# A change to a kernel

A Trainium2 kernel in raw Bass. Each change is traced through the code before it is run; then its result is given, and at the end why.

## The inputs

From the reference program:

~~~python
D_MODEL = 1024
BATCH = 1
SEQ = 256
DEPTH = 1
DEC_BATCH = 8
DEC_SEQ = 8
PAST_LEN = 1024
PAGE_SIZE = 128
HEAD_DIM = 64
NSA_HEADS = D_MODEL // 128
NSA_KV_GROUPS = 2
NSA_REP = NSA_HEADS // NSA_KV_GROUPS
CMP_BLOCK = 32
CMP_STRIDE = 16
CMP_HIDDEN = 2 * HEAD_DIM
SEL_BLOCK = 64
N_SEL = 16
WINDOW = 512
DIFF_HEADS = D_MODEL // 256
DIFF_DV = 2 * HEAD_DIM
ROT_DIM = HEAD_DIM // 4
ROPE_THETA = 500000.0
N_EXPERTS = 32
TOP_K = 4
D_FF = D_MODEL
SWIGLU_LIMIT = 7.0
SWIGLU_ALPHA = 1.702
RMS_EPS = 1e-5
Q_BLOCK = 128
SEL_Q_BLOCK = 32
EXPERT_BLOCK = 128
FORCE_BONUS = 1e4
SCALE = HEAD_DIM ** -0.5
Q_NSA_W = NSA_HEADS * HEAD_DIM
KV_NSA_W = 2 * NSA_KV_GROUPS * HEAD_DIM
GATE_NSA_W = 3 * NSA_HEADS
Q_DIFF_W = DIFF_HEADS * 2 * HEAD_DIM
V_DIFF_W = DIFF_HEADS * DIFF_DV
IN_COLS = Q_NSA_W + 3 * KV_NSA_W + GATE_NSA_W + 2 * Q_DIFF_W + V_DIFF_W + 2 * D_MODEL
kernel_name = 'nsa_diffattn_gated_moe_step'
~~~

The reference program's inputs, by name, type and shape:

~~~text
x_prompt: float32 [1, 256, 1024]
x_sample: float32 [8, 8, 1024]
cache_cmp_kv: float32 [1, 80, 128, 2, 2, 64]
cache_sel_kv: float32 [1, 80, 128, 2, 2, 64]
state_win_kv: float32 [1, 8, 512, 2, 2, 64]
cache_diff_k: float32 [1, 80, 128, 4, 2, 64]
cache_diff_v: float32 [1, 80, 128, 4, 128]
page_table: int32 [8, 8]
norm_mix: float32 [1, 1024]
w_in: float32 [1, 1024, 4888]
cmp_pe: float32 [1, 2, 32, 64]
w_cmp1: float32 [1, 2, 2048, 128]
w_cmp2: float32 [1, 2, 128, 64]
diff_lambda: float32 [1, 4, 64]
diff_subln: float32 [1, 128]
w_br_nsa: float32 [1, 512, 1024]
w_br_diff: float32 [1, 512, 1024]
w_out: float32 [1, 1024, 1024]
norm_ffn: float32 [1, 1024]
w_router: float32 [1, 1024, 32]
b_router: float32 [1, 32]
w_gate_up: float32 [1, 32, 1024, 2048]
b_gate_up: float32 [1, 32, 2048]
w_down: float32 [1, 32, 1024, 1024]
b_down: float32 [1, 32, 1024]
norm_final: float32 [1024]
~~~

## The kernel

This version passes the check below. Parts that the changes do not touch are left out, as marked.

~~~python
import numpy as np
import concourse.bass as bass
from concourse import mybir
from contextlib import ExitStack
F32 = mybir.dt.float32
BF16 = mybir.dt.bfloat16
I32 = mybir.dt.int32
U32 = mybir.dt.uint32
ALU = mybir.AluOpType
ACT = mybir.ActivationFunctionType
AX = mybir.AxisListType.X
D = 1024
KD = D // 128
SEQ = 256
NB, NT = 8, 8
NS = NB * NT
NTOK = SEQ + NS
ROWS = (128, 128, NS)
PAST, PAGE = 1024, 128
# ... lines 20 to 22 left out
HD = 64
SCALE = HD ** -0.5
EPS = 1e-5
CB, CS = 32, 16
NCP = (SEQ - CB) // CS + 1
NCC = (PAST + NT - CB) // CS + 1
SB = 64
NE, TOPK, DFF = 32, 4, 1024
LIM, ALPHA = 7.0, 1.702
LAMBDA0 = 0.8 - 0.6 * 1.0
NEG = -1e30
THETA = 500000.0
CHUNKS = ((0, 512), (512, 512), (1024, 280), (1304, 512), (1816, 512), (2328, 512),
          (2840, 512), (3352, 512), (3864, 512), (4376, 512))
P_CMP, P_SEL, P_WIN, P_GN, P_KD, P_VD, PW = 0, 256, 512, 768, 792, 1304, 1816
# ... lines 38 to 40 left out
def shape_constants():
    f = np.float32
    p = np.arange(128)
    tok = np.stack([p, 128 + p, PAST + p % NT])
    half = HD // 8
    inv = (f(THETA) ** (-np.arange(half, dtype=f) / f(half))).astype(f)
    ang = tok.astype(f)[:, :, None] * inv
# ... lines 48 to 55 stand in the diff
    a["cos"] = cos.transpose(1, 0, 2).reshape(128, -1)
    a["sin"] = sin.transpose(1, 0, 2).reshape(128, -1)
    kb, kt = np.arange(NS) // NT, np.arange(NS) % NT
    t = p % NT
    nsa = np.full((128, NB // 2, NS), NEG)
    for i in range(NB // 2):
        b = 2 * i + p // 64
        nsa[:, i] = np.where((kb[None] == b[:, None]) & (kt[None] <= t[:, None]), 0, NEG)
    a["newn"] = nsa.reshape(128, -1)
    dif = np.full((128, NB, NS), NEG)
    for b in range(NB):
        dif[:, b] = np.where((kb[None] == b) & (kt[None] <= t[:, None]), 0, NEG)
# ... lines 68 to 70 left out
    row, col = p[:, None], p[None]
    own = (row // 32 == col // 32) & (col % 32 < NT)
# ... lines 73 to 89 left out
    for group in (a, d):
        at, where = 0, {}
# ... lines 92 to 96 left out
class Steps:
    def __init__(self, eng, own, primed=()):
        self.eng, self.default, self.base, self.last = eng, own, {}, None
        self.n = {s.name: 1 for s in primed}
    def __call__(self, ins, sem=None):
        sem = sem or self.default
        self.n[sem.name] = self.n.get(sem.name, 0) + 1
        ins.then_inc(sem, 1)
        self.last = (sem, self.n[sem.name])
    def own(self):
        sem, n = self.last
        self.eng.wait_ge(sem, self.base.get(sem.name, 0) + n)
    def enter(self, i, per):
        self.start, self.per = dict(self.n), per
        self.base = {s: i * k for s, k in per.items()}
# ... lines 112 to 117 left out
        self.base, self.last = {}, None
def build(nc, io, const_a, at_a, const_b, at_b):
    ctx = ExitStack()
    with ctx:
        sem = lambda name: ctx.enter_context(nc.semaphore(name))
        arena = ctx.enter_context(nc.sbuf_tensor("arena", [128, 53200], F32))
        PS = ctx.enter_context(nc.psum_tensor("PS", [128, 8 * 512], F32))
        def at(off, *dims):
            n = int(np.prod(dims))
            v = arena[:, off:off + n]
            if len(dims) == 2:
                return v.rearrange("p (a b) -> p a b", b=dims[1])
            if len(dims) == 3:
                return v.rearrange("p (a b c) -> p a b c", b=dims[1], c=dims[2])
            if len(dims) == 4:
                return v.rearrange("p (a b c d) -> p a b c d", b=dims[1], c=dims[2], d=dims[3])
            return v
        def bank(k, n=512, off=0):
            return PS[:, 512 * k + off:512 * k + off + n]
# ... lines 137 to 143 left out
        hrows = at(18432, 3, 256)
        cmpT = at(18432, 4, 2, CS // 2, PAST // CS)
        kdT = at(18432, 4, PAST)
        xnT = at(22528, KD, NTOK)
        ropet = [at(25088 + 384 * k, 384) for k in range(4)]
# ... lines 149 to 156 stand in the diff
        winT, selT = at(31232, 2, WIN), at(32256, 2, PAST)
        proj = at(34304, 3, PW)
        onT, odT = at(39752, 4, NTOK), at(41032, 4, NTOK)
        cst = at(42312, const_a.shape[1])
        o = 42312 + const_a.shape[1]
        def alloc(*dims):
            nonlocal o
            o += int(np.prod(dims))
# ... lines 165 to 170 stand in the diff
        hid = alloc(2, 2, 126)
        kcT, vc = alloc(2, NCC), alloc(2, 128)
        pcT, w2 = alloc(2, 2, SEQ // 2), alloc(2, 64)
        gmix, sg, hb, peT = alloc(KD), alloc(1), alloc(2), alloc(CB)
        ssq, lam, lv = alloc(8), alloc(8), alloc(4)
        gates, gS = alloc(3, 24), alloc(NB // 2, 3)
        mx, nmx, sm, cf = alloc(2, 4), alloc(2, 4), alloc(4, 4), alloc(2, 4)
        dl, peraw = alloc(256), alloc(128)
        osm, onrm, odn = alloc(128), alloc(128), alloc(2, 128)
        pgs, mass, imp, dropm = alloc(NCC + 1), alloc(14, 4), alloc(14), alloc(14)
        smx, primer = alloc(8), alloc(16)
        zero = alloc(256)
        ptab = alloc(NB * NPAGE)[0:1, :].bitcast(I32)
        def const(name, *dims):
            off, n = at_a[name]
            return at(42312 + off, *(dims or (n,)))
        ident = const("ident")
# ... lines 188 to 193 left out
        def load(eng, name, dst, src, **kw):
            if name not in loaded:
                loaded[name] = [sem("load_" + name), 0]
            loaded[name][1] += 16
            eng.dma_start(dst, src, **kw).then_inc(loaded[name][0], 16)
        def arrived(eng, name):
            eng.wait_ge(loaded[name][0], loaded[name][1])
# ... lines 201 to 203 left out
        tp_full = sem("tp_full")
        tp_out = [sem("tp_out_act"), sem("tp_out_dve")]
# ... lines 206 to 209 left out
        squares = sem("squares")
        xn_stored = sem("xn_stored")
        xn_ready = sem("xn_ready")
        zeroed = sem("zeroed")
        roped = sem("roped")
# ... lines 215 to 222 stand in the diff
        def chunk_at(j):
            return {6: at(10240, KD, 512), 7: at(14336, KD, 512), 9: at(18432, KD, 512)}.get(j, wslot[CHUNK_SLOT[j]])
# ... lines 225 to 243 stand in the diff
                eng.wait_ge(sems[1], (n + 1) // 2)
        def pe_projection(pe, pairs, first, xnT=xnT):
            for n, (j0, j1) in enumerate(pairs):
                q = first + n
                for s, j in enumerate((j0, j1)):
# ... lines 249 to 274 left out
        l_tp, l_out = sem("l_tp"), [sem("l_out_act"), sem("l_out_dve")]
# ... lines 276 to 304 left out
        def sync_attention(sp, early):
# ... lines 306 to 308 left out
            def cmp_pages(i, first=False):
                for b in range(2):
                    for k in range(4):
                        for h in range(2):
# ... lines 313 to 315 left out
                            for q in range(2):
                                sp.dma_start(cmp_raw[64 * h:64 * h + 64, 4 * b + k].rearrange("p (m q d) -> p q m d", m=4, q=2)[:, q],
                                             cmp_d[bass.ds(pg, 1)].rearrange("a (p q) (m d) -> (a p) q m d", q=2, m=4)[:, q]).then_inc(cmp_in[2 * b + k // 2], 16)
            def sel_win_pages(i, first=False):
                for b in range(2):
                    for k in range(2):
                        for h in range(4):
# ... lines 323 to 325 left out
                            sp.dma_start(sel_raw[:, b, 4 * k + h], sel_d[bass.ds(pg, 1)].rearrange("a p n -> (a p) n")).then_inc(sel_in[2 * b + k], 16)
                for b in range(2):
                    sp.dma_start(win_raw[:, b], win_d[bass.ds(2 * i + b, 1)].rearrange("a (s p) n -> p (a s) n", p=128)).then_inc(win_in[b], 16)
            def dk_pages(i, b, first=False):
                for pg in range(NPAGE):
# ... lines 331 to 333 left out
                    sp.dma_start(dk_raw[:, pg], kd_d[bass.ds(page, 1)].rearrange("a p n -> (a p) n")).then_inc(dk_in[pg // 4], 16)
# ... lines 335 to 347 left out
        def pool_attention(pool, st):
            vd_d = io["cache_diff_v"][0].rearrange("n p h e -> n p (h e)")
            def values_in(i, b, first=False):
                for pg in range(NPAGE):
# ... lines 352 to 354 left out
                    pool.dma_start(dv_raw[b][pg], vd_d[bass.ds(page, 1)].rearrange("a p n -> (a p) n")).then_inc(dv_in[2 * b + pg // 4], 16)
            def queries_of(i, first=False):
                if not first:
                    past(pool, l_sc, i * 3)
                for src, dst in ((bd_raw, cur_raw), (bd_rot, cur_rot), (bd_dif, cur_dif)):
                    nc.gpsimd.tensor_copy(dst, src[:, bass.ds(2 * i, 2), :]).then_inc(l_cur, 1)
# ... lines 361 to 365 left out
            pool.wait_ge(tp_full, G_END)
# ... lines 367 to 373 left out
        def pe_attention(pe):
            out_done(pe, G_END - 1)
            with pe.Fori(0, PAIRS_OF_SEQ) as i:
                def tp(n, items, order=ident):
                    if n >= 2:
                        past(pe, l_out[n % 2], i * (L_TP // 2) + n // 2)
                    else:
                        past(pe, l_out[n % 2], i * (L_TP // 2))
                    for src, col in items:
                        r, c = src.shape[0], src.free_size()
                        last = nc.tensor.transpose(bank(n % 2)[0:c, col:col + r], src, order[0:r, 0:r])
                    last.then_inc(l_tp, 1)
                def keys_t(b):
                    for pg in range(NPAGE):
# ... lines 388 to 390 left out
                        if b == 1 and pg == 4:
                            pe.wait_ge(l_pn, i + 1)
                            nc.tensor.matmul(bank(2)[:, 0:NCC], const("rsum"), pn, start=True, stop=True).then_inc(l_grp, 1)
# ... lines 394 to 478 left out
                for br, n, j0 in ((1, NPAGE, 0), (2, WIN // PAGE, J_WIN), (0, 0, 0)):
                    raw = sel_raw if br == 1 else win_raw
                    for j in range(n + 1):
                        for b in range(2):
                            for g in range(2):
# ... lines 484 to 488 left out
                                elif br:
                                    base = (P_SEL if br == 1 else P_WIN) + 128 + 64 * g
# ... lines 491 to 502 left out
        def l_evac(eng, st, i, n, which, copy):
# ... lines 504 to 517 left out
            elif n < 8 or G_KD[1] <= n < G_KD[1] + 8:
# ... lines 519 to 525 left out
                st(copy(kdT[:, :, 128 * pg:128 * pg + 128], s4), l_out[which])
            elif G_P <= n < G_P + 3:
                if n < G_P + 2:
                    past(eng, l_pv, i * 3 + 1)
                j = {0: 0, 1: 4, 2: J_WIN}[n - G_P]
                st(copy(ptl[:, j:j + 4, :], s4), l_out[which])
            elif n == G_P + 3:
# ... lines 533 to 543 stand in the diff
                    s = src[:, 128 * b:128 * b + 128].rearrange("p (h x) -> p h x", h=4)[:, :, 0:NT]
                    st(nc.vector.tensor_scalar(d, s, sg, None, ALU.mult), l_out[which] if b else None)
            else:
                b = 0 if n < G_PD[1] else 1
                k = n - G_PD[b]
                past(eng, l_pv, i * 3 + 2 * b)
                if k < 2:
                    st(copy(ptl[:, 4 * k:4 * k + 4, :], s4), l_out[which])
                else:
                    st(copy(ptl[0:NS, J_NEW, :], src[0:NS, 0:128]), l_out[which])
        pn = alloc(NCC)
# ... lines 555 to 557 left out
        def act_attention(act, st):
            copy = lambda d, s: nc.scalar.activation(d, s, ACT.Copy)
            before, st = st, Steps(act, l_act, primed)
            with act.Fori(0, PAIRS_OF_SEQ) as i:
# ... lines 562 to 573 left out
                for c in range(2):
                    ins = nc.scalar.activation(hid[:, c], bank(2)[:, 4 * NCC * c:4 * NCC * (c + 1)].rearrange("p (g n) -> p g n", g=2),
# ... lines 576 to 593 left out
        def dve_attention(dve, st):
# ... lines 595 to 597 left out
            with dve.Fori(0, PAIRS_OF_SEQ) as i:
# ... lines 599 to 610 left out
                def dif_norm(b):
                    st(V.reciprocal(lcf[:, 3 + b:4 + b], lsum[:, 3 + b:4 + b]))
                    past(dve, l_pv, i * 3 + 1 + 2 * b)
                    st.own()
                    st(V.tensor_scalar(onrm, pv_dif, lcf[:, 3 + b:4 + b], None, ALU.mult), l_pv_out)
                    st(V.memset(lcf[:, 7:8], 0.0), l_on)
                    dve.wait_ge(l_join, i * 2 + b + 1)
                    st(V.tensor_copy(osq[:, b], joined), l_osq)
# ... lines 619 to 703 left out
        br_n, br_d = at(10240, 4, D), at(14336, 4, D)
# ... lines 705 to 777 left out
        def block_weights(eng, e, s, u):
            role, j = s // 4, s % 4
            dst, arrival = wring[role][:, 2 * j:2 * j + 2, :], e_in[s]
            if role < 2:
                src = wgu[e, :, 2 * j:2 * j + 2, D * role:D * role + D]
            else:
                src = wdn[e, :, j // 2, 2 * (j % 2):2 * (j % 2) + 2, :]
                if u:
                    dst, arrival = wdown2[j], e2_in[j]
            if not isinstance(e, int):
                src = src.rearrange("a p k n -> (a p) k n")
            eng.dma_start(dst, src).then_inc(arrival, 16)
        GATE_UP, DOWN = range(8), range(8, 12)
        def sync_merge(sp):
            def gate_chunk(j):
                c0, w = CHUNKS[j]
                sp.dma_start(chunk_at(j), w_in[:, :, c0:c0 + w]).then_inc(w_arrived[CHUNK_SLOT[j]], 16)
# ... lines 795 to 799 left out
            load(sp, "xn5", xnT5.rearrange("p k n -> p (k n)"), xn_dram)
# ... lines 801 to 803 left out
            past(sp, l_out[1], PAIRS_OF_SEQ * L_TP // 2)
            load(sp, "late", cstb, io["const_b"])
            load(sp, "late", gffn, io["norm_ffn"].rearrange("a (p k) -> p (a k)", k=KD))
            load(sp, "late", wr, io["w_router"][0].rearrange("(p k) e -> p k e", k=KD))
            load(sp, "late", rb, io["b_router"].to_broadcast([128, NE]))
            load(sp, "late", nfin, io["norm_final"].rearrange("(a n) -> a n", a=1).to_broadcast([128, D]))
            for s in range(3):
# ... lines 811 to 817 stand in the diff
                load(sp, "late", x5[0:ROWS[t], t, :], x_rows[t])
            load(sp, "wout", w_out, io["w_out"][0].rearrange("(k p) n -> p k n", p=128))
            sp.wait_ge(br_full, 5)
            for s in GATE_UP:
# ... lines 822 to 851 left out
        def pool_moe(pool, st):
# ... lines 853 to 855 left out
            def bias_rows(u, b):
                G.tensor_copy(bsel[u][0:96], b.to_broadcast([96, BS])).then_inc(bias_row[u], 1)
# ... lines 858 to 866 left out
        def pe_merge(pe):
            def tp(n, items):
                if n >= 2:
                    pe.wait_ge(m_out[n % 2], n // 2)
                for src, col in items:
                    r, c = src.shape[0], src.free_size()
                    last = nc.tensor.transpose(bank(n % 2)[0:c, col:col + r], src, ident[0:r, 0:r])
                last.then_inc(m_tp, 1)
# ... lines 875 to 925 left out
            mask = lambda t: msk16[0:ROWS[t], NE * t:NE * t + NE]
# ... lines 927 to 936 left out
            nc.tensor.matmul(bank(4)[:, 0:NE], nb[0:NE], dispatch_const("before")[0:NE], start=True, stop=True)
# ... lines 938 to 1026 left out
            def last_pair(i):
# ... lines 1028 to 1036 left out
                nc.tensor.transpose(bank(0)[:, 0:128], hg[:, 0:128], ident).then_inc(x_tp, 1)
# ... lines 1038 to 1060 left out
        def act_merge(act, st):
# ... lines 1062 to 1095 left out
            def picked_out(p):
                act.wait_ge(pick_full, p + 1)
                past(act, x_tp, p)
                for h in range(2):
                    A(hg[:, 512 * h:512 * h + 512], bank(h), ACT.Copy).then_inc(hg_ready, 1)
# ... lines 1101 to 1105 left out
            with act.Fori(0, more + NE // 2) as i:
                for u in range(2):
                    act.wait_ge(g1_ready, i * 2 + (u + 1))
                    A(sg1, g1, ACT.Sigmoid, scale=ALPHA).then_inc(sg_ready, 1)
# ... lines 1110 to 1113 left out
                    A(aT[u], bank(1 + 2 * u).rearrange("p (k n) -> p k n", k=4), ACT.Copy).then_inc(a_out, 1)
                    past(act, yb_full, i * 2 + (u + 1))
                    A(ypair[64 * u:64 * u + 64, 0:512], bank(6 + u)[0:64], ACT.Copy)
                    A(ypair[64 * u:64 * u + 64, 512:D], bank(6 + u)[64:128], ACT.Copy).then_inc(y_ready, 1)
# ... lines 1118 to 1121 left out
            def root(t):
                r = ROWS[t]
                act.wait_ge(var8, t + 1)
                st(A(ssf[0:r, 3 + t:4 + t], ssf[0:r, 3 + t:4 + t], ACT.Sqrt), root8)
# ... lines 1126 to 1128 left out
        def dve_merge(dve, st):
# ... lines 1130 to 1215 left out
            def steps_over(out, src, ge):
                cmp = ALU.is_ge if ge else ALU.is_gt
# ... lines 1218 to 1338 left out
        def _(sp):
            def store(dst, src):
                nonlocal n_stored
                n_stored += 16
                sp.dma_start(dst, src).then_inc(stored, 16)
            def load_chunk(j):
                c0, w, slot = *CHUNKS[j], CHUNK_SLOT[j]
                sp.dma_start(chunk_at(j)[:, :, 0:w], w_in[:, :, c0:c0 + w]).then_inc(w_arrived[slot], 16)
# ... lines 1347 to 1360 left out
            sp.dma_start(xn_dram, xnT.rearrange("p k n -> p (k n)")).then_inc(xn_stored, 16)
# ... lines 1362 to 1370 left out
            sp.wait_ge(gates_ready, 1)
# ... lines 1372 to 1394 left out
            for b in range(NB):
                for h in range(8):
                    load(sp, "gS", gS[64 * (b % 2) + 8 * h:64 * (b % 2) + 8 * h + 8, b // 2, :],
                         gate_dram[NT * b:NT * b + NT, 3 * h:3 * h + 3])
            sync_attention(sp, False)
        @block.gpsimd
        def _(pool):
            st = Steps(pool, pool_own)
            for v in (bd_raw, bd_rot, bd_dif, proj[64:128, 2], qraw[64:128, 2], qrot[64:128, 2], qdif[64:128, 2]):
                st(nc.gpsimd.memset(v, 0.0))
                st.own()
            nc.gpsimd.memset(zero, 0.0).then_inc(zeroed, 1)
# ... lines 1407 to 1412 stand in the diff
            def tp(n, items):
                if n >= 2:
                    pe.wait_ge(tp_out[n % 2], n // 2)
                for src, col in items:
                    r, c = src.shape[0], src.free_size()
                    last = nc.tensor.transpose(bank(n % 2)[0:c, col:col + r], src, ident[0:r, 0:r])
                last.then_inc(tp_full, 1)
            arrived(pe, "const")
# ... lines 1421 to 1429 left out
            for n, (t, what) in enumerate(qk_groups):
# ... lines 1431 to 1434 left out
                pe.wait_ge(roped, {"raw": 0, "rot": 1, "dif": 4, "kd": 5, "kc": 3}[what])
                src = {"raw": qraw[0:r, t], "rot": qrot[0:r, t], "dif": qdif[0:r, t], "kd": proj[0:r, t, P_KD:P_KD + 512]}
                if what == "kc":
                    cols = [P_SEL, P_WIN] + ([P_CMP, P_CMP + 128] if t < 2 else [])
                    tp(G_QK + n, [(proj[0:r, t, c:c + 128], r * k) for k, c in enumerate(cols)])
                else:
                    tp(G_QK + n, [(src[what][:, 128 * k:128 * k + 128], r * k) for k in range(4)])
# ... lines 1442 to 1486 stand in the diff
                    for k, rows in enumerate((pcT[:, c, 0, l:l + CS // 2 * (NCP - 1) + 1:CS // 2],
                                              pcT[:, c, 1, l:l + CS // 2 * (NCP - 1) + 1:CS // 2],
                                              peT[:, c * (CB // 2) + l:c * (CB // 2) + l + 1])):
                        last = nc.tensor.matmul(bank(7)[32 * k:32 * k + rows.free_size(), 128 * c:128 * c + 128], rows, w1[:, c, l, :],
                                                start=(l == 0), stop=(l == CB // 2 - 1))
                last.then_inc(ph_full, 1)
            def hidden_t():
                pe.wait_ge(ph_out, 1)
                for c in range(2):
                    for k, n in ((0, NCP), (1, NCP), (2, 1)):
                        col = 256 + 48 * c + 16 * k
                        last = nc.tensor.transpose(bank(7)[:, col:col + n], hrows[0:n, k, 128 * c:128 * c + 128],
                                                   ident[0:n, 0:n])
                last.then_inc(ph_full, 1)
            def compressed():
                pe.wait_ge(ph_out, 2)
                for g in range(2):
                    nc.tensor.matmul(bank(7)[64 * g:64 * g + 64, 352:352 + NCP], w2[:, 0, :], hid[:, 0, g, 0:NCP], start=True, stop=True)
                for g in range(2):
# ... lines 1506 to 1513 stand in the diff
                    arrived(pe, "w1")
# ... lines 1515 to 1534 stand in the diff
                j = PAIRS[q][s]
                eng.wait_ge(pj_full, 5 * (q % 3) + 2 * s + which + 1)
                place(copy, st, j, which, bank(proj_bank(q, 2 * s + which)), 128, which)
            eng.wait_ge(pj_full, 5 * (q % 3) + 5)
            place(copy, st, PAIRS[q][which], 2, bank(proj_bank(q, 4))[64 * which:64 * which + 64], 64, which)
        def place(copy, st, j, t, src, r, which):
            w = CHUNKS[j][1]
            src = src[:, 0:w]
            if j == 0:
                dst = qraw[0:r, t].rearrange("p (r g d) -> p r g d", r=4, g=2)
                src = src.rearrange("p (g r d) -> p r g d", r=4, g=2)
            elif j == 3:
                dst = qdif[0:r, t]
            else:
                off = {1: P_CMP, 2: P_WIN, 4: P_KD, 5: P_VD}[j]
                dst = proj[0:r, t, off:off + w]
            st(copy(dst, src), pj_out[which])
        def qk_out(st, n, which, copy):
# ... lines 1553 to 1577 left out
            for k, (d, s) in enumerate(parts):
                st(copy(d, s), tp_out[which] if k == len(parts) - 1 else None)
        def prompt_evac(eng, st, u, which, copy):
            if u >= 2:
                eng.wait_ge(pv_full, u - 1)
            for j in range(unit_groups(u)):
                g = G_UNIT[u] + j
# ... lines 1585 to 1601 stand in the diff
            copy = lambda d, s: nc.scalar.activation(d, s, ACT.Copy)
            def root(v):
                n = st.n.get("root_ready", 0) + 1
                act.wait_ge(var_ready, n)
                st(nc.scalar.activation(v, v, ACT.Sqrt), root_ready)
            for t in range(3):
                arrived(act, f"x{t}")
                st(nc.scalar.activation(at(31232 + 1024 * t, 1024)[0:ROWS[t]], xin[0:ROWS[t], t, :], ACT.Square,
                                        accum_out=ssq[0:ROWS[t], t:t + 1]), squares)
            arrived(act, "const")
            for n in (0, 2, 4):
                t, r = n // 2, ROWS[n // 2]
                root(ssq[0:r, 3 + t:4 + t])
                act.wait_ge(tp_full, n + 1)
                for k in range(4):
                    st(nc.scalar.activation(xnT[:, k, 128 * t:128 * t + r], bank(0)[:, r * k:r * k + r], ACT.Copy,
                                            scale=gmix[:, k:k + 1]), tp_out[0] if k == 3 else None)
            act.wait_ge(pool_own, 7)
            for q in range(3):
                projection_out(act, st, q, 0, copy)
                if q == 1:
                    act.wait_ge(pj_out[0], 6)
                    act.wait_ge(pj_out[1], 6)
                    nc.scalar.activation(gates, proj[:, :, P_GN:P_GN + 24], ACT.Sigmoid).then_inc(gates_ready, 1)
            act.wait_ge(tp_full, G_PE + 1)
            st(copy(peT, bank(0)[:, 0:CB]), tp_out[0])
            for n in range(15):
                if (G_QK + n) % 2 == 0:
                    act.wait_ge(tp_full, G_QK + n + 1)
                    qk_out(st, n, 0, copy)
            act.wait_ge(lam_sums, 1)
            nc.scalar.activation(lam[:, 2:4], lam[:, 0:2], ACT.Exp).then_inc(lam_exp, 1)
            def compress():
                act.wait_ge(ph_full, 3)
                hT = bank(7)[:, 256:352].rearrange("p (c k n) -> p c k n", c=2, n=16)
                st(copy(hb, hT[:, :, 2, 0]))
                st.own()
                for c in range(2):
                    last = nc.scalar.activation(hid[:, c, :, 0:NCP], hT[:, c, 0:2, 0:NCP], ACT.Gelu_apprx_tanh, bias=hb[:, c:c + 1])
                st(last, ph_out)
# ... lines 1642 to 1673 stand in the diff
            st = Steps(dve, dve_own)
            V = nc.vector
            def rstd(dst, src, n):
                st(V.tensor_scalar(dst, src, 1.0 / n, EPS, ALU.mult, ALU.add), var_ready)
                dve.wait_ge(root_ready, st.n["var_ready"])
                st(V.reciprocal(dst, dst))
                st.own()
            for t in range(3):
                r = ROWS[t]
                dve.wait_ge(squares, t + 1)
                rstd(ssq[0:r, 3 + t:4 + t], ssq[0:r, t:t + 1], D)
# ... lines 1685 to 1690 left out
                dve.wait_ge(tp_full, n + 1)
# ... lines 1692 to 1701 left out
            copy = V.tensor_copy
# ... lines 1703 to 1729 left out
            rope(heads(proj[:, :, P_KD:P_KD + 512]), heads(proj[:, :, P_KD:P_KD + 512]), 8)
            for n in range(15):
                if (G_QK + n) % 2 == 1:
                    dve.wait_ge(tp_full, G_QK + n + 1)
                    qk_out(st, n, 1, copy)
            dve.wait_ge(lam_exp, 1)
            st(V.tensor_tensor(lam[:, 4:5], lam[:, 3:4], lam[:, 2:3], ALU.subtract))
            st.own()
            st(V.tensor_scalar(lam[:, 4:5], lam[:, 4:5], LAMBDA0, None, ALU.subtract))
            st(V.memset(lv[:, 0:2], 1.0))
# ... lines 1740 to 1765 stand in the diff
                    st(V.tensor_tensor(c, c, lv, ALU.mult))
                else:
                    br = {"cmp": 0, "sel": 1, "win": 2}[kind]
                    st(V.tensor_tensor(c, c, gates[:, t, 12 * g:12 * g + 12].rearrange("p (r b) -> p r b", b=3)[:, :, br], ALU.mult))
                    if kind == "cmp":
# ... lines 1771 to 1815 stand in the diff
        'w_br_diff', 'w_out', 'norm_ffn', 'w_router', 'b_router', 'w_gate_up', 'b_gate_up', 'w_down', 'b_down',
        'norm_final']
_OUTS = [('y_prompt', (1, SEQ, D)), ('y_sample', (NB, NT, D)),
         ('new_cmp_kv_prompt', (1, 1, SEQ, 2, 2, HD)), ('new_cmp_kv_sample', (1, NB, NT, 2, 2, HD)),
         ('new_sel_kv_prompt', (1, 1, SEQ, 2, 2, HD)), ('new_sel_kv_sample', (1, NB, NT, 2, 2, HD)),
         ('new_win_kv_prompt', (1, 1, WIN, 2, 2, HD)), ('new_win_kv_sample', (1, NB, WIN, 2, 2, HD)),
         ('new_diff_k_prompt', (1, 1, SEQ, 4, 2, HD)), ('new_diff_k_sample', (1, NB, NT, 4, 2, HD)),
         ('new_diff_v_prompt', (1, 1, SEQ, 4, 128)), ('new_diff_v_sample', (1, NB, NT, 4, 128))]
def kernel(**inputs):
# ... lines 1825 to 1830 left out
    arrays, io = {}, {}
    for name in _INS:
        a = _np.ascontiguousarray(inputs[name])
        arrays["in_" + name] = a
        io[name] = nc.dram_tensor("in_" + name, a.shape, _mybir.dt.from_np(a.dtype), kind="ExternalInput").ap()
    for name, a in (("const_a", const_a), ("const_b", const_b)):
        arrays["in_" + name] = a
        io[name] = nc.dram_tensor("in_" + name, a.shape, _mybir.dt.from_np(a.dtype), kind="ExternalInput").ap()
    for name, shape in _OUTS:
        io[name] = nc.dram_tensor("out_" + name, shape, F32, kind="ExternalOutput").ap()
# ... lines 1841 to 1843 left out
~~~

## The check

Each version is built for the chip and then run in the instruction-level simulator with its race detector on. The run must end, and the outputs must be finite and agree with the reference within bounds. A version can fail by a data race, a semaphore race, a deadlock, NaN or inf, wrong values, a read of memory that it has not written, or a refusal by the build. The simulator fills memory that was never written with NaN and refuses most reads of bytes that still belong to an earlier tile.

## Change 1, to the kernel above

~~~diff
--- before.py
+++ after.py
@@ -48,8 +48,7 @@
     cos, sin = np.cos(ang).astype(f), np.sin(ang).astype(f)
     a = {}
     a["ident"] = np.eye(128)
-    k = np.arange(SEQ)
-    a["causal"] = np.where(k[None, None] <= tok[:2, :, None], 0, NEG).transpose(1, 0, 2).reshape(128, -1)
+    a["tri"] = np.where(p[None] <= p[:, None], 0, NEG)
     ends = np.arange(NCP) * CS + CB - 1
     a["cmpm"] = np.where(ends[None, None] <= tok[:2, :, None], 0, NEG).transpose(1, 0, 2).reshape(128, -1)
     a["cmpv"] = (tok[:2] >= CB - 1).T
@@ -149,8 +148,8 @@
         ebuf = at(22528, 2048)
         ptb = at(24576, 2048)
         qraw, qrot, qdif = (at(26624 + 1536 * k, 3, 512) for k in range(3))
-        ons, ods = at(19456, 2, 512), at(20480, 2, 4, 128)
-        pvt = at(21504, 512)
+        probs = [at(o1, 1024) for o1 in (22528, 23552, 19456)]
+        ods, osq2 = at(20480, 2, 512), at(21504, 1024)
         cmp_raw = at(14336, NPAGE, 512)
         dk_raw = at(26624, NPAGE, 512)
         qTraw, qTrot, qTd = (at(31232 + 1024 * k, 4, SEQ) for k in range(3))
@@ -165,6 +164,7 @@
             assert o <= 53200, o
             return at(o - int(np.prod(dims)), *dims)
         cmat = alloc(128)
+        ident16, seen16, cmpm16 = (alloc(n // 2).bitcast(BF16) for n in (128, 256, 32))
         bd_raw, bd_rot, bd_dif = alloc(NB, 64), alloc(NB, 64), alloc(NB, 128)
         cur_raw, cur_rot, cur_dif = alloc(2, 64), alloc(2, 64), alloc(2, 128)
         ksT, kwT, kdnT = alloc(NTOK), alloc(NTOK), alloc(4, NTOK)
@@ -215,8 +215,8 @@
         gates_ready = sem("gates_ready")
         lam_sums, lam_exp, lam_done = sem("lam_sums"), sem("lam_exp"), sem("lam_done")
         ph_full, ph_out, pkv_full, pkv_out = (sem(n) for n in ("ph_full", "ph_out", "pkv_full", "pkv_out"))
-        s_full, s_read, nmx_ready, e_ready = (sem(n) for n in ("s_full", "s_read", "nmx_ready", "e_ready"))
-        pv_full, pv_read = sem("pv_full"), sem("pv_read")
+        s_full, nmx_ready, e_ready, p_ready = (sem(n) for n in ("s_full", "nmx_ready", "e_ready", "p_ready"))
+        pv_full, nsa_out, dif_out, masks_ready = sem("pv_full"), sem("nsa_out"), sem("dif_out"), sem("masks_ready")
         od_ready = sem("od_ready")
         CHUNK_SLOT = (0, 1, 2, 3, 0, 1, 2, 3, 0, 1)
         CHUNK_USE = (1, 1, 1, 1, 2, 2, 2, 2, 3, 3)
@@ -225,19 +225,26 @@
         PAIRS = tuple((2 * q, 2 * q + 1) for q in range(5))
         def proj_bank(q, slot):
             return (2, 3, 5, 6, 4 if q % 2 == 0 else 7)[slot]
-        UNITS = [(kind, t, g) for t in range(2) for kind in ("sel", "win", "cmp", "dif") for g in range(2)]
+        UNITS = [(kind, t, g) for t, kinds in enumerate((("sel", "dif", "win", "cmp"), ("dif", "sel", "win", "cmp"))) for kind in kinds for g in range(2)]
+        NSA_LAST, DIF_LAST = [UNITS.index(("cmp", t, 1)) for t in range(2)], [UNITS.index(("dif", t, 1)) for t in range(2)]
         def unit_keys(u):
             kind, t, _ = UNITS[u]
             return NCP if kind == "cmp" else 128 * (t + 1)
         def unit_groups(u):
             kind, t, _ = UNITS[u]
-            return 1 if kind == "cmp" else t + 1
+            return 1 if kind in ("cmp", "dif") else t + 1
+        def unit_scores(u):
+            kind, t, _ = UNITS[u]
+            b0 = 512 * (2 + 2 * (u % 2))
+            return PS[:, b0:b0 + (1024 if t and kind != "cmp" else 512)].rearrange("p (m k) -> p m k", m=4)[:, :, 0:unit_keys(u)]
+        def unit_probs(u):
+            return probs[u % 3][:, 0:4 * unit_keys(u)].rearrange("p (m k) -> p m k", m=4)
         qk_groups = [(t, what) for t in range(3) for what in ("raw", "rot", "dif", "kd", "kc")]
         G_PE = 6
         G_QK = G_PE + 1
         G_UNIT = [G_QK + len(qk_groups) + sum(unit_groups(v) for v in range(u)) for u in range(len(UNITS) + 1)]
         G_OUT = G_UNIT[-1]
-        G_END = G_OUT + 4
+        G_END = G_OUT + 2
         def out_done(eng, n, sems=tp_out):
             eng.wait_ge(sems[0], n // 2 + 1)
             if n >= 1:
@@ -533,11 +540,11 @@
                 st(copy(ptl[0:NS, J_NEW:J_NEW + 2, :], s4[0:NS, 0:2]))
                 st(copy(ptl[0:NCC, J_NEW + 2, :], s4[0:NCC, 2]), l_out[which])
             elif n == G_O:
-                for par in range(2):
+                for g in range(2):
                     for b in range(2):
-                        d = onT[64 * par:64 * par + 64, :, bass.ds(i * 16 + (SEQ + NT * b), NT)]
-                        s = src[64 * par:64 * par + 64, 64 * b:64 * b + 64].rearrange("p (k r t) -> p k r t", r=2, t=NT)[:, :, par]
-                        st(copy(d, s), l_out[which] if par and b else None)
+                        d = onT[64 * g:64 * g + 64, :, bass.ds(i * 16 + (SEQ + NT * b), NT)]
+                        s = src[64 * g:64 * g + 64, 64 * b + 32 * g:64 * b + 32 * g + 32].rearrange("p (r t) -> p r t", t=NT)
+                        st(copy(d, s), l_out[which] if g and b else None)
             elif n == G_OD:
                 for b in range(2):
                     d = odT[:, :, bass.ds(i * 16 + (SEQ + NT * b), NT)]
@@ -811,7 +818,8 @@
                 load(sp, "bias", b32[32 * s:32 * s + 32, 0:2 * D], io["b_gate_up"][0])
                 load(sp, "bias", b32[32 * s:32 * s + 32, 2 * D:3 * D], io["b_down"][0])
             sp.wait_ge(pj_full, 20)
-            load(sp, "br", br_n, io["w_br_nsa"][0].rearrange("(k p) n -> p k n", p=128))
+            for g in range(2):
+                load(sp, "br", br_n[64 * g:64 * g + 64], io["w_br_nsa"][0].rearrange("(g r d) n -> g d r n", g=2, r=4)[g])
             load(sp, "br", br_d, io["w_br_diff"][0].rearrange("(k p) n -> p k n", p=128))
             sp.wait_ge(pj_full, 25)
             for t in range(3):
@@ -1407,6 +1415,11 @@
             for k, s in enumerate(primed):
                 nc.gpsimd.memset(primer[:, k:k + 1], 0.0).then_inc(s, 1)
             pool.wait_ge(zeroed, 1)
+            nc.gpsimd.memset(seen16[:, 0:128], 0.0).then_inc(masks_ready, 1)
+            arrived(pool, "const")
+            nc.gpsimd.tensor_copy(ident16, ident).then_inc(masks_ready, 1)
+            nc.gpsimd.tensor_copy(seen16[:, 128:256], const("tri")).then_inc(masks_ready, 1)
+            nc.gpsimd.tensor_copy(cmpm16[:, 0:2 * NCP], const("cmpm")).then_inc(masks_ready, 1)
             pool_attention(pool, st)
         @block.tensor
         def _(pe):
@@ -1442,45 +1455,49 @@
             def scores(u):
                 kind, t, g = UNITS[u]
                 if u >= 2:
-                    pe.wait_ge(s_read, u - 1)
-                nk = unit_keys(u)
-                b0 = 512 * (2 + 2 * (u % 2))
+                    pe.wait_ge(e_ready, u - 1)
+                nk, out = unit_keys(u), unit_scores(u)
+                mask = cmpm16[:, NCP * t:NCP * t + NCP] if kind == "cmp" else seen16[:, 256 - nk:256]
                 for m in range(4):
-                    out = PS[:, b0 + 256 * m:b0 + 256 * m + nk]
                     if kind == "dif":
                         h, c = 2 * g + m % 2, m // 2
                         q, k = qTd[64 * c:64 * c + 64, h], kdnT[64 * c:64 * c + 64, h, 0:nk]
                     else:
                         q = (qTraw if kind == "cmp" else qTrot)[64 * g:64 * g + 64, m]
                         k = {"sel": ksT, "win": kwT, "cmp": kcT.rearrange("p b n -> p (b n)")}[kind][64 * g:64 * g + 64, 0:nk]
-                    last = nc.tensor.matmul(out, q[:, 128 * t:128 * t + 128], k, start=True, stop=True)
+                    nc.tensor.matmul(out[:, m], q[:, 128 * t:128 * t + 128], k, start=True, stop=False)
+                    last = nc.tensor.matmul(out[:, m], ident16, mask, start=False, stop=True)
                 last.then_inc(s_full, 1)
             def probs_t(u):
-                nk, e0 = unit_keys(u), 1024 * (u % 2)
-                pe.wait_ge(e_ready, u + 1)
-                for j in range(unit_groups(u)):
-                    w = min(128, nk)
-                    tp(G_UNIT[u] + j, [(ebuf[:, e0 + m * nk + 128 * j:e0 + m * nk + 128 * j + w], 128 * m) for m in range(4)])
+                p = unit_probs(u)
+                pe.wait_ge(p_ready, u + 1)
+                if UNITS[u][0] == "dif":
+                    tp(G_UNIT[u], [(p[:, h, 128 * j:128 * j + 128], 256 * j + 128 * h) for j in range(UNITS[u][1] + 1) for h in range(2)])
+                else:
+                    w = min(128, unit_keys(u))
+                    for j in range(unit_groups(u)):
+                        tp(G_UNIT[u] + j, [(p[:, m, 128 * j:128 * j + w], 128 * m) for m in range(4)])
             def values(u):
                 kind, t, g = UNITS[u]
                 out_done(pe, G_UNIT[u + 1] - 1)
-                if u >= 2:
-                    pe.wait_ge(pv_read, u - 1)
-                ng, dv = unit_groups(u), 128 if kind == "dif" else 64
-                rows = NCP if kind == "cmp" else 128
-                for m in range(4):
-                    for j in range(ng):
-                        p0 = 1024 * (u % 2) + 512 * j + 128 * m
-                        if kind == "cmp":
-                            v = vc[0:NCP, 0, 64 * g:64 * g + 64]
-                        elif kind == "dif":
-                            h = 2 * g + m % 2
-                            v = proj[:, j, P_VD + 128 * h:P_VD + 128 * h + 128]
-                        else:
-                            base = (P_SEL if kind == "sel" else P_WIN) + 128 + 64 * g
-                            v = proj[:, j, base:base + 64]
-                        last = nc.tensor.matmul(bank(6 + u % 2)[:, dv * m:dv * m + dv], ptb[0:rows, p0:p0 + 128], v,
-                                                start=(j == 0), stop=(j == ng - 1))
+                p0 = 1024 * (u % 2)
+                if kind == "dif":
+                    if t and g == 0:
+                        pe.wait_ge(dif_out, 1)
+                    for h in range(2):
+                        for j in range(t + 1):
+                            head, c0 = 2 * g + h, p0 + 256 * j + 128 * h
+                            last = nc.tensor.matmul(bank(7)[:, 128 * head:128 * head + 128], ptb[:, c0:c0 + 128],
+                                                    proj[:, j, P_VD + 128 * head:P_VD + 128 * head + 128], start=(j == 0), stop=(j == t))
+                else:
+                    if t and kind == "sel" and g == 0:
+                        pe.wait_ge(nsa_out, 1)
+                    for j in range(unit_groups(u)):
+                        base = (P_SEL if kind == "sel" else P_WIN) + 128 + 64 * g
+                        v = vc[0:NCP, 0, 64 * g:64 * g + 64] if kind == "cmp" else proj[:, j, base:base + 64]
+                        rows = min(128, unit_keys(u))
+                        last = nc.tensor.matmul(bank(6)[64 * g:64 * g + 64], v, ptb[0:rows, p0 + 512 * j:p0 + 512 * j + 512],
+                                                start=(kind == "sel" and j == 0), stop=(kind == "cmp"))
                 last.then_inc(pv_full, 1)
             def hidden(c):
                 for l in range(CB // 2):
@@ -1506,8 +1523,9 @@
                     last = nc.tensor.matmul(bank(7)[0:NCP, 368 + 64 * g:432 + 64 * g], hid[:, 1, g, 0:NCP], w2[:, 1, :], start=True, stop=True)
                 last.then_inc(pkv_full, 1)
             out_done(pe, G_QK + 14)
+            pe.wait_ge(masks_ready, 4)
             n = len(UNITS)
-            for s in range(n + 2):
+            for s in range(n + 3):
                 if s < n:
                     scores(s)
                 if s == 0:
@@ -1515,20 +1533,20 @@
                     hidden(0)
                 if s == 3:
                     compressed()
-                if 1 <= s <= n:
-                    probs_t(s - 1)
+                if 2 <= s <= n + 1:
+                    probs_t(s - 2)
                 if s == 1:
                     hidden(1)
                 if s == 3:
                     pe.wait_ge(pkv_out, 1)
-                if s >= 2:
-                    values(s - 2)
+                if s == n + 2:
+                    pe.wait_ge(od_ready, 1)
+                    for t in range(2):
+                        tp(G_OUT + t, [(ods[:, t, 128 * k:128 * k + 128], 128 * k) for k in range(4)])
+                if s >= 3:
+                    values(s - 3)
                 if s == 2:
                     hidden_t()
-            pe.wait_ge(od_ready, 1)
-            for t in range(2):
-                tp(G_OUT + 2 * t, [(ons[:, t, 128 * k:128 * k + 128], 128 * k) for k in range(4)])
-                tp(G_OUT + 2 * t + 1, [(ods[:, t, k, :], 128 * k) for k in range(4)])
             pe_attention(pe)
         def projection_out(eng, st, q, which, copy):
             for s in range(2):
@@ -1585,17 +1603,14 @@
                 if g % 2 == which:
                     eng.wait_ge(tp_full, g + 1)
                     rows = min(128, unit_keys(u))
+                    w = 256 * (UNITS[u][1] + 1) if UNITS[u][0] == "dif" else 512
                     p0 = 1024 * (u % 2) + 512 * j
-                    st(copy(ptb[0:rows, p0:p0 + 512], bank(g % 2)[0:rows, :]), tp_out[which])
-        def prompt_out(st, g, t, k, which):
-            src = bank(g % 2).rearrange("p (k n) -> p k n", k=4)
-            dst = (onT if k == 0 else odT)[:, :, 128 * t:128 * t + 128]
-            if k == 0:
-                ins = nc.scalar.activation(dst, src, ACT.Copy) if which == 0 else nc.vector.tensor_copy(dst, src)
-            else:
-                ins = (nc.scalar.activation(dst, src, ACT.Copy, scale=sg) if which == 0
-                       else nc.vector.tensor_scalar(dst, src, sg, None, ALU.mult))
-            st(ins, tp_out[which])
+                    st(copy(ptb[0:rows, p0:p0 + w], bank(g % 2)[0:rows, 0:w]), tp_out[which])
+        def prompt_out(st, t, which):
+            src = bank((G_OUT + t) % 2).rearrange("p (k n) -> p k n", k=4)
+            dst = odT[:, :, 128 * t:128 * t + 128]
+            st(nc.scalar.activation(dst, src, ACT.Copy, scale=sg) if which == 0
+               else nc.vector.tensor_scalar(dst, src, sg, None, ALU.mult), tp_out[which])
         @block.scalar
         def _(act):
             st = Steps(act, act_own)
@@ -1642,32 +1657,40 @@
                 act.wait_ge(pkv_full, 1)
                 st(copy(kcT.rearrange("p b n -> p (b n)")[:, 0:NCP], bank(7)[:, 352:352 + NCP]))
                 st(copy(vc[0:NCP, 0, :], bank(7)[0:NCP, 368:496]), pkv_out)
+            def exps(u):
+                s, p = unit_scores(u), unit_probs(u)
+                act.wait_ge(nmx_ready, u + 1)
+                if u >= 3:
+                    act.wait_ge(tp_full, G_UNIT[u - 2])
+                if u >= 4:
+                    act.wait_ge(p_ready, u - 3)
+                for m in range(4):
+                    st(nc.scalar.activation(p[:, m], s[:, m], ACT.Exp, bias=nmx[:, u % 2, m:m + 1], scale=SCALE,
+                                            accum_out=sm[:, u % 4, m:m + 1]), e_ready if m == 3 else None)
+            act.wait_ge(xn_stored, 16)
             n = len(UNITS)
-            for s in range(n + 1):
+            for s in range(n + 3):
                 if s == 2:
                     act.wait_ge(ph_full, 2)
                     for k, rows in ((0, NCP), (1, NCP), (2, 1)):
                         st(copy(hrows[0:rows, k], bank(7)[32 * k:32 * k + rows, 0:256]), ph_out if k == 2 else None)
                 if s == 3:
                     compress()
-                if s >= 1:
-                    prompt_evac(act, st, s - 1, 0, copy)
                 if s < n:
-                    nk, e0 = unit_keys(s), 1024 * (s % 2)
-                    act.wait_ge(nmx_ready, s + 1)
-                    if s >= 4:
-                        act.wait_ge(pv_read, s - 3)
-                    for m in range(4):
-                        e = ebuf[:, e0 + m * nk:e0 + (m + 1) * nk]
-                        st(nc.scalar.activation(e, e, ACT.Exp, bias=nmx[:, s % 2, m:m + 1], scale=SCALE,
-                                                accum_out=sm[:, s % 4, m:m + 1]), e_ready if m == 3 else None)
-            root(ssq)
-            for t in range(2):
-                for k in range(2):
-                    g = G_OUT + 2 * t + k
-                    if g % 2 == 0:
-                        act.wait_ge(tp_full, g + 1)
-                        prompt_out(st, g, t, k, 0)
+                    exps(s)
+                if 2 <= s <= n + 1:
+                    prompt_evac(act, st, s - 2, 0, copy)
+                if s - 3 == DIF_LAST[1]:
+                    root(ssq)
+                if s == n + 2:
+                    for t in range(2):
+                        if (G_OUT + t) % 2 == 0:
+                            act.wait_ge(tp_full, G_OUT + t + 1)
+                            prompt_out(st, t, 0)
+                if s - 3 in NSA_LAST:
+                    t = NSA_LAST.index(s - 3)
+                    act.wait_ge(pv_full, s - 2)
+                    st(copy(onT[:, :, 128 * t:128 * t + 128], bank(6).rearrange("p (k n) -> p k n", k=4)), nsa_out)
             act_attention(act, st)
         @block.vector
         def _(dve):
@@ -1740,26 +1763,17 @@
             st.own()
             st(V.tensor_copy(lv[:, 2:4], lam[:, 4:5].to_broadcast([128, 2])))
             st(V.scalar_tensor_tensor(cmat, const("c1"), lam[:, 4:5], const("c0"), ALU.mult, ALU.add), lam_done)
-            def masked(u):
-                kind, t, g = UNITS[u]
-                nk, e0, b0 = unit_keys(u), 1024 * (u % 2), 512 * (2 + 2 * (u % 2))
+            def maxima(u):
                 dve.wait_ge(s_full, u + 1)
-                if u >= 2:
-                    dve.wait_ge(tp_full, G_UNIT[u - 1])
-                m = (const("cmpm", 2, NCP) if kind == "cmp" else const("causal", 2, SEQ))[:, t, 0:nk]
-                e = ebuf[:, e0:e0 + 4 * nk].rearrange("p (m k) -> p m k", m=4)
-                s = PS[:, b0:b0 + 1024].rearrange("p (m k) -> p m k", m=4)[:, :, 0:nk]
-                st(V.tensor_tensor(e, s, m.unsqueeze(1).to_broadcast([128, 4, nk]), ALU.add), s_read)
-                st.own()
-                st(V.reduce_max(mx[:, u % 2], e, AX))
+                st(V.reduce_max(mx[:, u % 2], unit_scores(u), AX))
                 st.own()
                 if u >= 2:
                     dve.wait_ge(e_ready, u - 1)
                 st(V.tensor_scalar(nmx[:, u % 2], mx[:, u % 2], -SCALE, None, ALU.mult), nmx_ready)
-            def combine(u):
+            def weigh(u):
                 kind, t, g = UNITS[u]
-                c = cf[:, u % 2]
-                dve.wait_ge(pv_full, u + 1)
+                c, p = cf[:, u % 2], unit_probs(u)
+                dve.wait_ge(e_ready, u + 1)
                 st(V.reciprocal(c, sm[:, u % 4]))
                 st.own()
                 if kind == "dif":
@@ -1771,45 +1785,39 @@
                         st.own()
                         st(V.tensor_scalar(c, c, const("cmpv")[:, t:t + 1], None, ALU.mult))
                 st.own()
+                st(V.tensor_tensor(p, p, c.unsqueeze(2).to_broadcast([128, 4, unit_keys(u)]), ALU.mult), None if kind == "dif" else p_ready)
                 if kind == "dif":
-                    pv = bank(6 + u % 2).rearrange("p (m e) -> p m e", m=4)
-                    tm = pvt.rearrange("p (m e) -> p m e", m=4)
-                    st(V.tensor_tensor(tm, pv, c.unsqueeze(2).to_broadcast([128, 4, 128]), ALU.mult), pv_read)
                     st.own()
-                    st(V.tensor_tensor(ods[:, t, 2 * g:2 * g + 2, :], tm[:, 0:2], tm[:, 2:4], ALU.add))
-                else:
-                    pv = bank(6 + u % 2)[:, 0:256].rearrange("p (m e) -> p m e", m=4)
-                    dst = ons[:, t, 256 * g:256 * g + 256].rearrange("p (m e) -> p m e", m=4)
-                    out = dst if kind == "sel" else pvt[:, 0:256].rearrange("p (m e) -> p m e", m=4)
-                    st(V.tensor_tensor(out, pv, c.unsqueeze(2).to_broadcast([128, 4, 64]), ALU.mult), pv_read)
-                    if kind != "sel":
+                    st(V.tensor_tensor(p[:, 0:2], p[:, 0:2], p[:, 2:4], ALU.add), p_ready)
+            def dif_norm():
+                st(V.tensor_tensor(osq2, ods.rearrange("p t e -> p (t e)"), ods.rearrange("p t e -> p (t e)"), ALU.mult))
+                st.own()
+                st(V.reduce_sum(ssq, osq2.rearrange("p (a e) -> p a e", e=128), AX))
+                st.own()
+                rstd(ssq, ssq, 128)
+                o8 = ods.rearrange("p t (h e) -> p (t h) e", e=128)
+                st(V.tensor_tensor(o8, o8, ssq.unsqueeze(2).to_broadcast([128, 8, 128]), ALU.mult), od_ready)
+            dve.wait_ge(gates_ready, 1)
+            n = len(UNITS)
+            for s in range(n + 3):
+                if 1 <= s <= n:
+                    weigh(s - 1)
+                if s < n:
+                    maxima(s)
+                if 2 <= s <= n + 1:
+                    prompt_evac(dve, st, s - 2, 1, copy)
+                if s - 3 in DIF_LAST:
+                    t = DIF_LAST.index(s - 3)
+                    dve.wait_ge(pv_full, s - 2)
+                    st(copy(ods[:, t], bank(7)), dif_out)
+                    if t:
                         st.own()
-                        st(V.tensor_tensor(dst, dst, out, ALU.add))
-                st.own()
-            dve.wait_ge(gates_ready, 1)
-            dve.wait_ge(xn_stored, 16)
-            n = len(UNITS)
-            for s in range(n + 2):
-                if s < n:
-                    masked(s)
-                if 1 <= s <= n:
-                    prompt_evac(dve, st, s - 1, 1, copy)
-                if s >= 2:
-                    combine(s - 2)
-            sq = at(24576, 1024)
-            st(V.tensor_tensor(sq, ods.rearrange("p t h e -> p (t h e)"), ods.rearrange("p t h e -> p (t h e)"), ALU.mult))
-            st.own()
-            st(V.reduce_sum(ssq, sq.rearrange("p (a e) -> p a e", e=128), AX))
-            st.own()
-            rstd(ssq, ssq, 128)
-            o8 = ods.rearrange("p t h e -> p (t h) e")
-            st(V.tensor_tensor(o8, o8, ssq.unsqueeze(2).to_broadcast([128, 8, 128]), ALU.mult), od_ready)
-            for t in range(2):
-                for k in range(2):
-                    g = G_OUT + 2 * t + k
-                    if g % 2 == 1:
-                        dve.wait_ge(tp_full, g + 1)
-                        prompt_out(st, g, t, k, 1)
+                        dif_norm()
+                if s == n + 2:
+                    for t in range(2):
+                        if (G_OUT + t) % 2 == 1:
+                            dve.wait_ge(tp_full, G_OUT + t + 1)
+                            prompt_out(st, t, 1)
             dve_attention(dve, st)
 _INS = ['x_prompt', 'x_sample', 'cache_cmp_kv', 'cache_sel_kv', 'state_win_kv', 'cache_diff_k', 'cache_diff_v',
         'page_table', 'norm_mix', 'w_in', 'cmp_pe', 'w_cmp1', 'w_cmp2', 'diff_lambda', 'diff_subln', 'w_br_nsa',
~~~

### Trace

1. Hunks in order.
- Constants: `causal` (512 columns) becomes `tri` (128).
- Arena: `probs` at 22528, 23552 and 19456; `ods` at 20480; `osq2` at 21504..22528.
- Allocations: three bf16 tiles (64 + 128 + 16 words).
- Semaphores: `s_read`, `pv_read` go; `p_ready`, `nsa_out`, `dif_out`, `masks_ready` come.
- `UNITS` order, `unit_scores`, `unit_probs`; `G_END = G_OUT + 2`.
- Decode evacuation `G_O` and the `br_n` load go group-major.
- Pool builds the masks.
- PE: mask by matmul, transposes two steps late, values three steps late into banks 6 and 7.
- ACT: `exps` from PSUM, `onT` copies, earlier `root`.
- DVE: `maxima`, `weigh`, `dif_norm`.

2. Numbers. There are 16 units. t=0: sel 0,1, dif 2,3, win 4,5, cmp 6,7. t=1: dif 8,9, sel 10,11, win 12,13, cmp 14,15. `NSA_LAST` = [7,15], `DIF_LAST` = [3,9]. G_QK = 7, G_UNIT[0] = 22. t=0 has 8 groups and t=1 has 2+4+4+2 = 12, so G_OUT = 42 and G_END = 44. Space falls: 384 constant words leave and 208 arrive.

3. Are the masks built, legal and in time? `seen16` is 256 bf16: columns 0..127 are zero, 128..255 are `tri`. `seen16[:, 256-nk:256]` gives `tri` at nk=128 and zeros then `tri` at nk=256, which is causal for both t. NCP = 15, so 30 of 32 `cmpm16` columns are filled and read. Pool touches only SBUF, and its three copies come after `arrived(pool, "const")`; PE waits `masks_ready` 4, the full count. -1e30 fits bf16, and 0 times it is zero, so no NaN arises.

4. Accumulation in the score banks. For each m, a start matmul is followed at once by `start=False` on the same columns. The next m's start clears bits in the bank, but m's pair is finished by then. The Trainium skill's PSUM page says such a clear hurts only a group still open; none is. At 512 words one bank holds four 128-column slots; at 1024 two slots sit per bank, so no output crosses a bank.

5. Bank 6 stays open across units. `start=(kind == "sel" and j == 0)` fires for g=0 on partitions 0..63 and g=1 on 64..127, whole quadrants apart, covering all 512 columns. Sel comes first among the NSA kinds for each t. Later matmuls add. Could dif's start clear it? Dif uses bank 7. Before t=1, `pe.wait_ge(nsa_out, 1)` at u=10 follows ACT's bank 6 copy at s=10.

6. Bank 7 is shared with compression. `hidden`, `hidden_t` and `compressed` run at s=0..3; PE waits `pkv_out` 1 at s=3, which follows ACT's last bank 7 read. The first dif values are u=2 at s=5. For u=8 at s=11, `dif_out` 1 follows the DVE copy of s=6. No overlap remains.

7. Slot reuse. `scores(u)` waits `e_ready` u-1, so exps(u-2) has read its banks, itself after `maxima(u-2)` by `nmx_ready`. `exps(u)` waits `tp_full` G_UNIT[u-2], so unit u-3's transposes are over; at u=3 that is 23. `sm[u % 4]` is guarded by `p_ready` u-3. `ptb` half u%2 is guarded by `pv_full` u-1. `nmx` is guarded by `e_ready` u-1 in `maxima`.

8. First writes over old bytes. The probabilities at 22528 overlie `xnT`; ACT now holds `act.wait_ge(xn_stored, 16)`. DVE lost that wait, yet its first `ptb` write needs transposes, which follow `weigh(0)` and so `e_ready` 1. `probs[2]` at 19456 is first written at s=2; ACT's `ph_full` 2 wait stands ahead of `exps(2)` in that step, so even compression weights there would be finished with. What else lived there is left out, though the old `ons` used the same words.

9. Deadlock by hand. s=3: PE scores(3) needs exps(1); `compressed` needs `ph_out` 2 from ACT's `compress`, which needs `ph_full` 3 from PE s=2. PE s=2 needs `p_ready` 1 from DVE s=1. ACT then waits `pkv_full`, which PE supplies before `probs_t(1)`. Middle, s=12: DVE does weigh(11), maxima(12), evacuation 10, then waits `pv_full` 10, that is values(9) in PE s=12; its needs come from s=11. `dif_norm` waits `root_ready`; ACT reaches `root(ssq)` at s=12 after exps(12), already fed. Last, s=18: `od_ready` was given at s=12; groups 42 and 43 wait for 21 evacuations each, present since s=17; ACT evacuates 42, then waits `pv_full` 16 from values(15), which is next on PE. It moves.

10. Arithmetic and layout. `weigh` has an own wait before each use of `c`, and a second between the dif product and the add. Dif m = h + 2c, so `p[:, 0:2] + p[:, 2:4]` joins the two maps with the second weighted by `lv`. Transposed columns 256j+128h equal `c0`; the evacuated width 256(t+1) covers them. NSA output is d on 64g rows and (m, q) on columns, so `onT[64g+d, r]`; `br_n[64g+d, r]` takes row (g r d). For decode, 64b + 32g + 8r + t is head 4g+r, consistent with the old 64b + 8(2k+par) + t. The old code took head 2k+par from row half `par`, so a half cannot have meant the group; the filling of `osm` is left out, and duplicated halves are the reading that fits.

11. The tail. `tp_full` 44 now comes before values(15), so Pool may start its loads while PE still reads `ptb` and `vc`. Do they overlap? `dv_raw`'s address is left out. `queries_of` writes only `cur_*`, and what SP waits on is left out. Bank 6: PE does not wait for `nsa_out` 2. The decode transposes use banks 0 and 1, and group 2 needs `l_out[0]` from ACT, which runs after the `onT` copy in ACT's FIFO. A bank 6 write before that group would race, but none is printed. Readers of prompt `onT` are ordered the same way.

12. `osq2` reaches 22528, inside the 4096-word block at 18432 that `kdT` reuses; those writes follow `l_tp`, after PE took `od_ready`.

13. Weighing. No printed line gives a fault. The riskiest access is Pool's load after `tp_full` G_END against values(15), resting on unseen addresses; next is ACT's last bank 6 read, closed by `past(pe, l_out[n % 2], ...)` and ACT order. The forecast is a pass, with a data race as the main alternative.

Verdict before the run: it passes the check (chance of passing: 77 in 100).

### Result

The version failed with a data race.

~~~text
PsumBankConflict: PSUM bank conflict (core 0): PE WRITE(PS) and the earlier PE WRITE(PS) both use PSUM bank 2, partitions 0-31, and nothing orders them: the earlier instruction is PE instruction #342 and engine PE is only synchronized with PE instructions through #235. PSUM collision: two Tensor Engine matmuls from different row tiles (stationary operands at SBUF partitions 0 and 64, tiling mode 64x128) write the same PSUM bank quadrant (partitions 0-127 and 0-127) without ordering. The PE array runs different row tiles of one tiling mode concurrently; on trn2 this is NRT error 1004 (PSUM_COLLISION) at 4 or more fp32 columns per matmul and silently wrong sums at 1-2 columns.
Prior Instruction I-3556 :  PE Matmult out=[dt.float32@PS_set+1152:[[4096, 128], [1, 128]]] in=[dt.float32@arena_set+47806:[[53200, 64], [1, 128]], dt.float32@arena_set+33536:[[53200, 64], [1, 128]]] start_tensor_calc=True stop_tensor_calc=False tile_size=(64, 128) tile_position=(0, 0) 
Current Instruction I-3558 :  PE Matmult out=[dt.float32@PS_set+1280:[[4096, 128], [1, 128]]] in=[dt.float32@arena_set+3452286:[[53200, 64], [1, 128]], dt.float32@arena_set+3438080:[[53200, 64], [1, 128]]] start_tensor_calc=True stop_tensor_calc=False tile_size=(64, 128) tile_position=(64, 0) 
~~~

## Trying a fix

The message reports two TensorE writes into bank 2 from row tiles 0 and 64 with nothing ordering them. The offsets PS+1152 and PS+1280 are slots m=1 and m=2 of unit 2, `("dif", 0, 0)`, whose b0 is 1024. For "dif", `c = m // 2` picks partitions `64 * c`, so m=1 reads 0..63 and m=2 reads 64..127. The old slots lay 256 words apart, which put the two c values in separate banks. In `unit_scores` the width 512 for t=0 spaces them by 128 and puts all four in one bank. The mask matmul between them brings no semaphore order. Unit 3 has the same slip in bank 4. A repair must give each c its own bank; widening only the dif units does so without a new wait. NSA units keep one row group, `64 * g`.

~~~diff
--- before.py
+++ after.py
@@ -237,5 +237,5 @@
             kind, t, _ = UNITS[u]
             b0 = 512 * (2 + 2 * (u % 2))
-            return PS[:, b0:b0 + (1024 if t and kind != "cmp" else 512)].rearrange("p (m k) -> p m k", m=4)[:, :, 0:unit_keys(u)]
+            return PS[:, b0:b0 + (1024 if kind == "dif" or (t and kind != "cmp") else 512)].rearrange("p (m k) -> p m k", m=4)[:, :, 0:unit_keys(u)]
         def unit_probs(u):
             return probs[u % 3][:, 0:4 * unit_keys(u)].rearrange("p (m k) -> p m k", m=4)
~~~

Units 2 and 3 now space their slots by 256 words, so m=0,1 and m=2,3 fall in different banks: 2 and 3, or 4 and 5. PE, DVE and ACT all take the view from `unit_scores`, and the old code used both banks for every unit, so no space is added and `e_ready` still guards reuse. The remaining risk is a second fault in later units or at the tail, near Pool's loads or bank 6, which the early stop hid. Chance of passing: 76 in 100.

The patched version passed the check.

The pass confirms that separate banks for the two row tiles clear the conflict and that the check finds no second fault behind it; the patched version was not run on a chip. The patch cures the fault and gives up only the one-bank packing of the t=0 dif scores. One sentence goes too far: "A repair must give each c its own bank". A wait between the two row tiles' writes would also do.

## Why change 1 failed

The deciding rule comes from the message and the Trainium skill's PSUM page: different row tiles of one tiling mode must not write one bank × quadrant unordered. On a chip that page gives error 1004 at 4 or more columns, and here there are 128. Whether the mask matmul issued between the pair would keep them apart on a chip was not tried.

The trace in hindsight. Step 4 went wrong. It wrote "At 512 words one bank holds four 128-column slots" and tested only whether a start clears an open group and whether an output crosses a bank. It never listed the start partitions of the stationary operands.

Running m = 0..3 for u=2 would have given row tiles 0, 0, 64, 64, all in bank 2. The removed `out = PS[:, b0 + 256 * m:b0 + 256 * m + nk]` put them in banks 2, 2, 3, 3.

Step 13's "No printed line gives a fault" falls with it. Its riskiest access, Pool's load after `tp_full` G_END, is untouched by the repair, and the patched version passed. The recounted unit order, G_UNIT sums and semaphore counts agree with the code.

To carry over. When a change packs matmul outputs closer together in PSUM, list for each output its bank and the start partition of its stationary operand. Two row tiles of one tiling mode in one bank × quadrant need a wait or an explicit drain between them, or separate banks or quadrants.
